# A change to a kernel

A Trainium2 kernel in raw Bass. Each change is traced through the code before it is run; then its result is given, and at the end why.

## The inputs

From the reference program:

~~~python
D_MODEL = 1024
BATCH = 1
SEQ = 256
DEPTH = 2
HEAD_DIM = 64
D_MIX = D_MODEL
NSA_HEADS = (D_MIX // 2) // HEAD_DIM
NSA_KV_HEADS = 2
NSA_GROUP = NSA_HEADS // NSA_KV_HEADS
CMP_LEN = 32
CMP_STRIDE = 16
CMP_HIDDEN = 256
SLC_BLOCK = 64
SLC_TOPK = 16
WINDOW = 512
WIN_BLOCK = 128
SEL_QBLOCK = 64
N_BRANCH = 3
CONV_CH = D_MIX // 4
CONV_K = 31
RET_HEADS = (D_MIX // 4) // HEAD_DIM
RET_CHUNK = 128
ROPE_BASE = 10000.0
D_FF = ((8 * D_MODEL // 3 + 255) // 256) * 256
N_EXPERTS = 8
TOP_K = 2
MOE_BLOCK = 256
NSA_Q_W = NSA_HEADS * HEAD_DIM
NSA_KV_W = NSA_KV_HEADS * HEAD_DIM
NSA_GATE_W = NSA_HEADS * N_BRANCH
RET_W = RET_HEADS * HEAD_DIM
IN_SPLITS = (NSA_Q_W, NSA_KV_W, NSA_KV_W, NSA_KV_W, NSA_KV_W, NSA_KV_W, NSA_KV_W, NSA_GATE_W, 2 * CONV_CH, RET_W, RET_W, RET_W, RET_W)
D_IN = NSA_Q_W + 6 * NSA_KV_W + NSA_GATE_W + 2 * CONV_CH + 4 * RET_W
NEG_INF = -1e30
FORCE_SCORE = 1e9
EPS = 1e-6
kernel_name = 'hybrid_nsa_conformer_retention_moe'
def setup_inputs(seed: int = 0) -> dict:
    key = jax.random.key(seed)
    ks = jax.random.split(key, 20)
    L = DEPTH
    ND = (DEPTH + 1) // 2
    NM = DEPTH // 2
    nrm = lambda k, shape, s: jax.random.normal(k, shape, jnp.float32) * s
    return {
        'x': nrm(ks[0], (BATCH, SEQ, D_MODEL), 1.0),
        'ln_attn': 1.0 + nrm(ks[1], (L, D_MODEL), 0.1),
        'w_in': nrm(ks[2], (L, D_MODEL, D_IN), D_MODEL ** -0.5),
        'cmp_pe': nrm(ks[3], (L, 2, CMP_LEN, HEAD_DIM), 0.1),
        'cmp_w1': nrm(ks[4], (L, 2, CMP_LEN * HEAD_DIM, CMP_HIDDEN), (CMP_LEN * HEAD_DIM) ** -0.5),
        'cmp_w2': nrm(ks[5], (L, 2, CMP_HIDDEN, HEAD_DIM), CMP_HIDDEN ** -0.5),
        'conv_w': nrm(ks[6], (L, CONV_K, CONV_CH), CONV_K ** -0.5),
        'conv_b': nrm(ks[7], (L, CONV_CH), 0.02),
        'conv_ln_g': 1.0 + nrm(ks[8], (L, CONV_CH), 0.1),
        'conv_ln_b': nrm(ks[9], (L, CONV_CH), 0.02),
        'conv_pw': nrm(ks[10], (L, CONV_CH, CONV_CH), CONV_CH ** -0.5),
        'ret_gn': 1.0 + nrm(ks[11], (L, RET_W), 0.1),
        'w_out': nrm(ks[12], (L, D_MIX, D_MODEL), D_MIX ** -0.5),
        'ln_ffn': 1.0 + nrm(ks[13], (L, D_MODEL), 0.1),
        'ffn_w13': nrm(ks[14], (ND, D_MODEL, 2 * D_FF), D_MODEL ** -0.5),
        'ffn_w2': nrm(ks[15], (ND, D_FF, D_MODEL), D_FF ** -0.5),
        'router': nrm(ks[16], (NM, D_MODEL, N_EXPERTS), D_MODEL ** -0.5),
        'moe_w13': nrm(ks[17], (NM, N_EXPERTS, D_MODEL, 2 * D_FF), D_MODEL ** -0.5),
        'moe_w2': nrm(ks[18], (NM, N_EXPERTS, D_FF, D_MODEL), D_FF ** -0.5),
        'ln_final': 1.0 + nrm(ks[19], (D_MODEL,), 0.1),
    }
def setup_inputs(seed=0):
    import zlib
    import numpy as np
    out = dict(_drawn_inputs(seed))
    spreads = {}
    factors = {'conv_ln_b': 3.084}
    for name, (base, spread) in spreads.items():
        noise = np.random.default_rng([zlib.crc32(name.encode()), seed]).standard_normal(out[name].shape)
        drawn = base * np.exp(spread * noise) if base else spread * noise
        out[name] = __import__('jax').numpy.asarray(drawn.astype(out[name].dtype))
    for name, factor in factors.items():
        out[name] = (out[name] * factor).astype(out[name].dtype)
    return out
~~~

## The kernel

This version passes the check below. Parts that the changes do not touch are left out, as marked.

~~~python
from contextlib import ExitStack
import numpy as np
import concourse.bass as bass
from concourse import mybir
F32 = mybir.dt.float32
F32R = mybir.dt.float32r
I32 = mybir.dt.int32
ALU = mybir.AluOpType
ACT = mybir.ActivationFunctionType
AX = mybir.AxisListType
P = 128
D = 1024
T = 256
NT = T // P
KD = D // P
DEPTH = 2
HD = 64
HEADS = 8
HPG = 4
CMP_STRIDE, CMP_LEN, CMP_HID = 16, 32, 256
NBLK = T // CMP_STRIDE - CMP_LEN // CMP_STRIDE + 1
CB = 16
CONV_CH, CONV_K = 256, 31
NC = CONV_CH // P
RET_HEADS = 4
D_FF = 2816
FC = 256
STEPS = D_FF // FC
EXPERTS = 8
SCALE = HD ** -0.5
NEG = -1e30
EPS, LN_EPS = 1e-6, 1e-5
ARENA = 22330
SLOTS = 3
SLOT = 6144
FFN_ITEM = KD * 2 * FC + (FC // P) * D
MIX_ITEMS = (KD * 768, KD * 768, KD * 536, KD * 768, 16 * CMP_HID + 2 * P, 16 * CMP_HID + 2 * HD + 2 * CONV_CH,
             KD * 512, KD * 512)
MIX_OFF = [sum(MIX_ITEMS[:n]) * P for n in range(len(MIX_ITEMS) + 1)]
MIX_FILLS = [len([m for m in range(len(MIX_ITEMS)) if m % SLOTS == s]) for s in range(SLOTS)]
FFN_FILLS = [len([m for m in range(STEPS) if m % SLOTS == s]) for s in range(SLOTS)]
CONSTS = {}
CONST_COLS = 0
# ... lines 44 to 48 left out
PARAMS = {}
PARAM_COLS = 0
# ... lines 51 to 54 left out
UNITS = [(br, g, i, c, n) for br in range(2) for g in range(2) for i, c, n in ((0, 0, 4), (1, 0, 2), (1, 2, 2))]
CONV_PARTS = 8
MIXER = (
# ... lines 58 to 67 left out
PSUM_GROUPS = {"norm": 4, "q": 1, "ks": 1, "score": 1, "kcv": 1, "cg": 1, "ca": 1, "probT": 1, "vsw": 1, "pv": 1,
# ... lines 69 to 71 left out
BANKS = 8
LAST_READ = (("ks", 0, 0), ("ca", 0, 0), ("rqk", 1, 0), ("rvg", 1, 0), ("cmpkv", 0, 0), ("conv_pw", 0, 0),
             ("out", 0, 1), ("out", 1, 1))
LAST_STEP = [max(j for j in range(STEPS) if j % SLOTS == s) for s in range(SLOTS)]
LAST_ITEM = [max(m for m in range(len(MIX_ITEMS)) if m % SLOTS == s) for s in range(SLOTS)]
GROUP = {}
# ... lines 78 to 83 left out
def spread(ap, axis, n):
    u = ap.unsqueeze(axis)
    shape = list(u.shape)
    shape[axis] = n
    return u.broadcast_to(shape)
def hybrid_trunk_kernel(nc, x_in, consts_in, params_in, mix_in, ffn_in, moe_in, router_in, final_in, out):
    with ExitStack() as ctx:
        def sb(name, shape, dt=F32):
            return ctx.enter_context(nc.sbuf_tensor(name, shape, dt))
        def sem(name):
            return ctx.enter_context(nc.semaphore(name))
        ps = ctx.enter_context(nc.psum_tensor("ps", [P, BANKS, 512], F32))
# ... lines 96 to 105 left out
        def arena_of():
            at = [0]
            def view(name, shape):
                n = int(np.prod(shape[1:]))
                v = arena[:, at[0]:at[0] + n]
                at[0] += n
                assert at[0] <= ARENA, (name, at[0])
                dims = " ".join(f"a{i}" for i in range(1, len(shape)))
                return v.rearrange(f"p ({dims}) -> p {dims}", **{f"a{i}": shape[i] for i in range(1, len(shape))})
            return view
# ... lines 116 to 159 left out
        gT = ffn("gT", [P, 3, FC // P, P])
        logit = ffn("logit", [P, NT, EXPERTS])
        rcmp = ffn("rcmp", [P, 3, NT, EXPERTS, EXPERTS])
        rwork = ffn("rwork", [P, 4, NT, EXPERTS])
        rmax = ffn("rmax", [P, 2, NT])
        sel = ffn("sel", [P, NT, EXPERTS + 1])
        gate = ffn("gate", [P, NT, EXPERTS + 1])
        rank = ffn("rank", [P, NT, EXPERTS + 1])
        cnt = ffn("cnt", [P, EXPERTS])
        cmx = ffn("cmx", [P, 1])
        over = sb("over", [P, 1], I32)
        pick = ffn("pick", [P, NT, P])
        spill = ffn("spill", [P, NT, P])
        spillT = ffn("spillT", [P, T])
        xeT = ffn("xeT", [P, KD, P])
        ye = ffn("ye", [P, 2, 512])
        res = xn
        bank_full = [sem(f"bank_full{b}") for b in range(BANKS)]
        bank_free = [sem(f"bank_free{b}") for b in range(BANKS)]
        slot_full = [sem(f"slot_full{s}") for s in range(SLOTS)]
        s_in = sem("s_in")
        s_x = sem("s_x")
        s_zero = sem("s_zero")
        s_ss = sem("s_ss")
        s_ms = sem("s_ms")
        s_root = sem("s_root")
        s_xn = sem("s_xn")
        s_amax = sem("s_amax")
        s_exp = sem("s_exp")
        s_cs2 = sem("s_cs2")
        s_cexp = sem("s_cexp")
        s_cprob = sem("s_cprob")
        s_conv = sem("s_conv")
        s_cvar = sem("s_cvar")
        s_croot = sem("s_croot")
        s_cln = sem("s_cln")
        s_rvar = sem("s_rvar")
        s_rroot = sem("s_rroot")
        s_ret = sem("s_ret")
        s_osum = sem("s_osum")
        v_done = sem("v_done")
        a_done = sem("a_done")
        s_up = sem("s_up")
        s_silu = sem("s_silu")
        s_gated = sem("s_gated")
        s_gtp = sem("s_gtp")
        s_gT = sem("s_gT")
        s_down = sem("s_down")
        s_dense = sem("s_dense")
        s_logit = sem("s_logit")
        s_lcopy = sem("s_lcopy")
        s_m1 = sem("s_m1")
        s_rexp = sem("s_rexp")
        s_sel = sem("s_sel")
        s_rankp = sem("s_rankp")
        s_over = sem("s_over")
        s_pick = sem("s_pick")
        s_spill = sem("s_spill")
        s_gather = sem("s_gather")
        s_xeT = sem("s_xeT")
        s_spt = sem("s_spt")
        s_sptc = sem("s_sptc")
        s_ye = sem("s_ye")
        s_scat = sem("s_scat")
        s_xadd = sem("s_xadd")
        s_res = sem("s_res")
        s_out = sem("s_out")
        def const(name, n=None):
            a, w = CONSTS[name]
            return cst[:, a:a + (n or w)]
        def param(l, name):
            a, w = PARAMS[name]
            return par[:, l, a:a + w]
        ident = const("ident")
        INPUTS = 5
        def bank(l, stage, k=0, j=0):
            return ps[:, GROUP[(l, stage, k, j)][0], :]
        def full(eng, l, stage, k=0, j=0):
            b, n = GROUP[(l, stage, k, j)]
            eng.wait_ge(bank_full[b], n)
        def freed(eng, l, stage, k=0, j=0):
            b, n = GROUP[(l, stage, k, j)]
            eng.wait_ge(bank_free[b], n)
        def is_full(ins, l, stage, k=0, j=0):
            ins.then_inc(bank_full[GROUP[(l, stage, k, j)][0]], 1)
        def is_free(ins, l, stage, k=0, j=0):
            ins.then_inc(bank_free[GROUP[(l, stage, k, j)][0]], 1)
        def mix_fill(l, m):
            s = m % SLOTS
            return l * (MIX_FILLS[s] + FFN_FILLS[s]) + m // SLOTS + 1
        def ffn_base(l, s):
            return l * (MIX_FILLS[s] + FFN_FILLS[s]) + MIX_FILLS[s]
        def item(m):
            return ring[:, m % SLOTS, 0:MIX_ITEMS[m]]
        block = ctx.enter_context(nc.Block())
        @block.sync
        def _(sp):
            sp.dma_start(x[:], x_in.rearrange("(i p) d -> p i d", p=P)).then_inc(s_x, 16)
            sp.dma_start(cst[:], consts_in).then_inc(s_in, 16)
            sp.dma_start(par[:], params_in).then_inc(s_in, 16)
            def ffn_items(l, u0, tiles, src):
                for j in range(STEPS):
                    s = j % SLOTS
                    if j >= SLOTS:
                        sp.wait_ge(s_down, u0 + tiles * (j - SLOTS + 1))
                    else:
                        full(sp, l, *LAST_READ[LAST_ITEM[s]])
                        if l:
                            sp.wait_ge(s_down, u0 - STEPS + LAST_STEP[s] + 1)
                    sp.dma_start(ring[:, s, :], src(j)).then_inc(slot_full[s], 16)
            for l in range(DEPTH):
                for m, n in enumerate(MIX_ITEMS):
                    s = m % SLOTS
                    if m >= SLOTS:
                        full(sp, l, *LAST_READ[m - SLOTS])
                    elif l:
                        sp.wait_ge(s_down, NT * (LAST_STEP[s] + 1))
                    src = mix_in[l, MIX_OFF[m]:MIX_OFF[m + 1]].rearrange("(p n) -> p n", p=P)
                    sp.dma_start(item(m), src).then_inc(slot_full[s], 16)
                    if l == 0 and m == 1:
                        sp.dma_start(router[:], router_in).then_inc(s_in, 16)
                        sp.dma_start(gfin[:], final_in).then_inc(s_in, 16)
                if l == 0:
                    ffn_items(0, 0, NT, lambda j: ffn_in[j])
                else:
                    with sp.Fori(0, EXPERTS) as e:
                        ffn_items(1, NT * STEPS + e * STEPS, 1, lambda j: moe_in[e * STEPS + j])
            sp.wait_ge(s_over, 1)
            more = sp.value_load(over[0:1, 0:1], min_val=0, max_val=1)
            with sp.If(more > 0):
                with sp.Fori(0, EXPERTS) as e:
                    ffn_items(1, NT * STEPS + (EXPERTS + e) * STEPS, 1, lambda j: moe_in[e * STEPS + j])
            for i in range(NT):
                sp.wait_ge(s_res, i + 1)
                sp.dma_start(out[i * P:(i + 1) * P, :], res[:, i, :]).then_inc(s_out, 16)
            sp.wait_ge(s_out, NT * 16)
        @block.tensor
        def _(pe):
            def mm(o, lhsT, rhs, first, last):
                return nc.tensor.matmul(o, lhsT, rhs, start=first, stop=last, skip_group_check=True)
            def flip(o, a):
                return nc.tensor.transpose(o, a, ident)
            def begin(l, stage, k=0, j=0):
                b, n = GROUP[(l, stage, k, j)]
                if n > 1:
                    pe.wait_ge(bank_free[b], n - 1)
                return ps[:, b, :]
            def landed(l, m):
                pe.wait_ge(slot_full[m % SLOTS], 16 * mix_fill(l, m))
            def width_major(o, m, width, col):
                w = item(m).rearrange("p (k n) -> p k n", k=KD)
                for k in range(KD):
                    last = mm(o, w[:, k, col:col + P], hT[:, k, :], k == 0, k == KD - 1)
                return last
            def token_major(o, m, i, col, n):
                w = item(m).rearrange("p (k n) -> p k n", k=KD)
                for k in range(KD):
                    last = mm(o, hT[:, k, i * P:(i + 1) * P], w[:, k, col:col + n], k == 0, k == KD - 1)
                return last
# ... lines 319 to 533 left out
            def up(b, i, s, lhsT, half):
                w = ring[:, s, 0:KD * 2 * FC].rearrange("p (k n) -> p k n", k=KD)
                for k in range(4 * half, 4 * half + 4):
                    last = mm(ps[:, b, :], lhsT[:, k, i * P:(i + 1) * P], w[:, k, :], k == 0, k == KD - 1)
                if half:
                    last.then_inc(s_up, 1)
            def turn(b, u):
                pe.wait_ge(s_gated, u + 1)
                if not isinstance(u, int) or u > 0:
                    pe.wait_ge(s_gT, u)
                for c in range(FC // P):
                    last = flip(ps[:, 3, c * P:(c + 1) * P], gated[:, b, c * P:(c + 1) * P])
                last.then_inc(s_gtp, 1)
            def down(b, u, s, y0, first, final):
                pe.wait_ge(s_gT, u + 1)
                w = ring[:, s, KD * 2 * FC:].rearrange("p (c n) -> p c n", c=FC // P)
                for c in range(FC // P):
                    for n in range(2):
                        last = mm(ps[:, y0 + n, :], gT[:, b, c, :], w[:, c, n * 512:(n + 1) * 512],
                                  first and c == 0, final and c == FC // P - 1)
                last.then_inc(s_down, 1)
            def steps(tiles, lhsT, u0, base, before_sums=None):
                def unit(j, g, i):
                    v = j * tiles + i
                    u = u0 + v + g * (SLOTS * tiles)
                    if i == 0:
                        pe.wait_ge(slot_full[j % SLOTS], 16 * (base[j % SLOTS] + (j // SLOTS + 1) + g))
                    if not isinstance(u, int) or u > 1:
                        pe.wait_ge(s_gated, u - 1)
                    up(v % 3, i, j % SLOTS, lhsT, 0)
                    if v:
                        turn((v - 1) % 3, u - 1)
                    up(v % 3, i, j % SLOTS, lhsT, 1)
                    if v == 1 and before_sums is not None:
                        before_sums()
                    if v:
                        jp, ip = divmod(v - 1, tiles)
                        down((v - 1) % 3, u - 1, jp % SLOTS, 4 + 2 * ip, jp == 0, False)
                for j in range(2):
                    for i in range(tiles):
                        unit(j, 0, i)
                with pe.Fori(0, (STEPS - 2) // SLOTS) as g:
                    for j in range(2, 2 + SLOTS):
                        for i in range(tiles):
                            unit(j, g, i)
            def last_down(tiles, u0):
                v = tiles * STEPS - 1
                turn(v % 3, u0 + v)
                down(v % 3, u0 + v, (STEPS - 1) % SLOTS, 4 + 2 * (tiles - 1), False, True)
            def dense():
                for q in range(4):
                    freed(pe, 0, "norm", 1, q)
                steps(NT, hT, 0, [ffn_base(0, s) for s in range(SLOTS)])
                last_down(NT, 0)
            def gather(n):
                pe.wait_ge(s_pick, n + 1)
                for half in range(2):
                    for q in range(4):
                        c = 4 * half + q
                        for i in range(NT):
                            last = mm(ps[:, 6 + half, q * P:(q + 1) * P], xn[:, i, c * P:(c + 1) * P],
                                      pick[:, i, :], i == 0, i == NT - 1)
                    last.then_inc(s_gather, 1)
            def experts(rnd):
                n0 = rnd * (EXPERTS + 1)
                if rnd:
                    pe.wait_ge(s_xadd, 4 * EXPERTS)
                gather(n0)
                with pe.Fori(0, EXPERTS) as e:
                    ex = e + rnd * EXPERTS
                    ue = NT * STEPS + ex * STEPS
                    pe.wait_ge(s_xeT, 2 * (n0 + e) + 2)
                    steps(1, xeT, ue, [ffn_base(1, s) + FFN_FILLS[s] * ex for s in range(SLOTS)],
                          lambda: pe.wait_ge(s_ye, 2 * ex))
                    pe.wait_ge(s_xadd, 4 * ex)
                    gather(n0 + e + 1)
                    last_down(1, ue)
                    pe.wait_ge(s_spill, ex + 1)
                    pe.wait_ge(s_gT, ue + STEPS)
                    for i in range(NT):
                        last = flip(ps[:, 3, i * P:(i + 1) * P], spill[:, i, :])
                    last.then_inc(s_spt, 1)
                    pe.wait_ge(s_sptc, ex + 1)
                    pe.wait_ge(s_xeT, 2 * (n0 + e) + 4)
                    for i in range(NT):
                        for n in range(2):
                            if i == 0:
                                pe.wait_ge(s_ye, 2 * ex + (n + 1))
                            else:
                                pe.wait_ge(s_xadd, 4 * ex + (n + 1))
                            mm(ps[:, 6 + n, :], spillT[:, i * P:(i + 1) * P], ye[:, n, :], True, True)\
                                .then_inc(s_scat, 1)
            pe.wait_ge(s_in, INPUTS * 16 - 16)
            mixer(0)
            dense()
            mixer(1)
            for q in range(4):
                freed(pe, 1, "norm", 1, q)
            for i in range(NT):
                for k in range(KD):
                    last = mm(ps[:, 0, i * EXPERTS:(i + 1) * EXPERTS], hT[:, k, i * P:(i + 1) * P], router[:, k, :],
                              k == 0, k == KD - 1)
            last.then_inc(s_logit, 1)
            pe.wait_ge(s_sel, 1)
            n = EXPERTS + 1
            mm(ps[:, 1, 0:n], const("before"), sel[:, 0, :], True, True)
            mm(ps[:, 1, n:2 * n], const("before"), sel[:, 1, :], True, False)
            mm(ps[:, 1, n:2 * n], const("ones"), sel[:, 0, :], False, True)
            mm(ps[:, 1, 2 * n:3 * n], const("ones"), sel[:, 0, :], True, False)
            mm(ps[:, 1, 2 * n:3 * n], const("ones"), sel[:, 1, :], False, True).then_inc(s_rankp, 1)
            pe.wait_ge(s_over, 1)
            experts(0)
            more = pe.value_load(over[0:1, 0:1], min_val=0, max_val=1)
            with pe.If(more > 0):
                experts(1)
        @block.scalar
        def _(act):
            A = nc.scalar.activation
            def rms_squares(n):
                for i in range(NT):
                    A(xn[:, i, :], x[:, i, :], ACT.Square, accum_out=stat[:, 0, i:i + 1]).then_inc(s_ss, 1)
                act.wait_ge(s_ms, n + 1)
                A(stat[:, 2, :], stat[:, 1, :], ACT.Sqrt).then_inc(s_root, 1)
            def mixer(l):
                for stage, k in MIXER:
                    if stage == "norm":
                        if k == 0 and l == 0:
                            act.wait_ge(s_x, 16)
                        elif k == 0:
                            act.wait_ge(s_dense, 4)
                        else:
                            for q in range(4):
                                freed(act, l, "out", q // 2, q % 2)
                        rms_squares(2 * l + k)
                    elif stage == "q":
                        full(act, l, stage, k)
                        is_free(A(qT[:, 2 * k:2 * k + 2, :], bank(l, stage, k).rearrange("p (c t) -> p c t", c=2),
                                  ACT.Copy), l, stage, k)
                    elif stage == "cg":
                        full(act, l, stage)
                        is_free(A(sig[:], bank(l, stage).rearrange("p (c t) -> p c t", c=NC), ACT.Sigmoid), l, stage)
                    elif stage == "vsw":
                        full(act, l, stage)
                        is_free(A(vv[:].rearrange("p i b g d -> p (i b g d)"), bank(l, stage), ACT.Copy), l, stage)
                    elif stage == "rvg":
                        full(act, l, stage, k)
                        o = bank(l, stage, k)
                        A(rv[:, k, :, :].rearrange("p h d -> p (h d)"), o[:, 0:256], ACT.Copy)
                        is_free(A(rgate[:, k, :, :].rearrange("p h d -> p (h d)"), o[:, 256:512], ACT.Silu),
                                l, stage, k)
                    elif stage == "gl":
                        full(act, l, stage)
                        is_free(A(gates[:].rearrange("p i h b -> p (i h b)"), bank(l, stage)[:, 0:NT * 24],
                                  ACT.Sigmoid), l, stage)
                    elif stage == "score":
                        br, g, i, c0, n = UNITS[k]
                        keys = (i + 1) * P
                        act.wait_ge(s_amax, l * len(UNITS) + k + 1)
# ... lines 692 to 728 left out
                    elif stage == "convT":
                        act.wait_ge(s_cvar, l + 1)
                        A(clst[:, 3, :], clst[:, 2, :], ACT.Sqrt).then_inc(s_croot, 1)
                    elif stage == "retnorm":
                        act.wait_ge(s_rvar, l + 1)
                        A(rst[:, 3, :, :], rst[:, 2, :, :], ACT.Sqrt).then_inc(s_rroot, 1)
                    elif stage == "convB":
                        full(act, l, stage)
                        g, b = param(l, "conv_g"), param(l, "conv_beta")
                        for c in range(NC):
                            last = A(cact[:, c, :], bank(l, stage)[:, c * T:(c + 1) * T], ACT.Silu,
                                     bias=b[:, c:c + 1], scale=g[:, c:c + 1])
                        is_free(last, l, stage)
                    elif stage == "attn_sum":
                        full(act, l, stage, k)
                        is_free(A(catT[:, 0:4, k * P:(k + 1) * P],
                                  bank(l, stage, k).rearrange("p (q t) -> p q t", q=4), ACT.Copy), l, stage, k)
                    elif stage in ("conv_pw", "retcat"):
                        full(act, l, stage)
                        m = 4 if stage == "conv_pw" else 6
                        is_free(A(catT[:, m:m + 2, :], bank(l, stage).rearrange("p (q t) -> p q t", q=2), ACT.Copy),
                                l, stage)
            def turned(b, u):
                if not isinstance(u, int) or u > 1:
                    act.wait_ge(s_down, u - 1)
                act.wait_ge(s_gtp, u + 1)
                A(gT[:, b, :, :], ps[:, 3, 0:FC].rearrange("p (c t) -> p c t", c=FC // P), ACT.Copy)\
                    .then_inc(s_gT, 1)
            def steps(tiles, u0):
                def unit(j, g, i):
                    v = j * tiles + i
                    u = u0 + v + g * (SLOTS * tiles)
                    if v:
                        turned((v - 1) % 3, u - 1)
                    if not isinstance(u, int) or u > 1:
                        act.wait_ge(s_gated, u - 1)
                    act.wait_ge(s_up, u + 1)
                    A(silu[:, v % 3, :], ps[:, v % 3, 0:FC], ACT.Silu).then_inc(s_silu, 1)
                for j in range(2):
                    for i in range(tiles):
                        unit(j, 0, i)
                with act.Fori(0, (STEPS - 2) // SLOTS) as g:
                    for j in range(2, 2 + SLOTS):
                        for i in range(tiles):
                            unit(j, g, i)
            def dense():
                steps(NT, 0)
                turned((NT * STEPS - 1) % 3, NT * STEPS - 1)
            def experts(rnd):
                n0 = rnd * (EXPERTS + 1)
                def picked(n):
                    for half in range(2):
                        act.wait_ge(s_gather, 2 * n + (half + 1))
                        for q in range(4):
                            c = 4 * half + q
                            last = A(xeT[:, c, :], ps[:, 6 + half, q * P:(q + 1) * P], ACT.Copy,
                                     scale=param(1, "ln_ffn")[:, c:c + 1])
                        last.then_inc(s_xeT, 1)
                picked(n0)
                with act.Fori(0, EXPERTS) as e:
                    ex = e + rnd * EXPERTS
                    ue = NT * STEPS + ex * STEPS
                    steps(1, ue)
                    picked(n0 + e + 1)
                    turned((STEPS - 1) % 3, ue + STEPS - 1)
                    act.wait_ge(s_spt, ex + 1)
                    A(spillT[:], ps[:, 3, 0:T], ACT.Copy).then_inc(s_sptc, 1)
                    act.wait_ge(s_down, ue + STEPS)
                    if rnd:
                        act.wait_ge(s_scat, 4 * EXPERTS)
                    act.wait_ge(s_scat, 4 * ex)
                    A(ye[:, 0, :], ps[:, 4, :], ACT.Copy).then_inc(s_ye, 1)
                    A(ye[:, 1, :], ps[:, 5, :], ACT.Copy).then_inc(s_ye, 1)
            act.wait_ge(s_in, INPUTS * 16 - 16)
            mixer(0)
            dense()
            mixer(1)
            act.wait_ge(s_m1, 2)
            A(rwork[:, 1, :, :], rwork[:, 0, :, :], ACT.Exp).then_inc(s_rexp, 1)
            act.wait_ge(s_over, 1)
            experts(0)
            more = act.value_load(over[0:1, 0:1], min_val=0, max_val=1)
            with act.If(more > 0):
                experts(1)
            act.wait_ge(s_xadd, 4 * EXPERTS)
            rms_squares(2 * DEPTH)
        @block.vector
        def _(dve):
            V = nc.vector
            made = [0]
            def link(ins):
                made[0] += 1
                ins.then_inc(v_done, 1)
                dve.wait_ge(v_done, made[0])
            def rms_apply(n, gain=None):
                dve.wait_ge(s_ss, NT * (n + 1))
                V.tensor_scalar(stat[:, 1, :], stat[:, 0, :], 1.0 / D, EPS, ALU.mult, ALU.add).then_inc(s_ms, 1)
                dve.wait_ge(s_root, n + 1)
                link(V.reciprocal(stat[:, 3, :], stat[:, 2, :]))
                if gain is None:
                    for i in range(NT):
                        V.tensor_scalar(xn[:, i, :], x[:, i, :], stat[:, 3, i:i + 1], None, ALU.mult)\
                            .then_inc(s_xn, 1)
                else:
                    for i in range(NT):
                        V.scalar_tensor_tensor(out=res[:, i, :], in0=x[:, i, :], scalar=stat[:, 3, i:i + 1],
                                               in1=gain, op0=ALU.mult, op1=ALU.mult).then_inc(s_res, 1)
            def conv_part(l, part):
                w = param(l, "conv_w").rearrange("p (c k) -> p c k", c=NC)
                b = param(l, "conv_b")
                taps = range(part * CONV_K // CONV_PARTS, (part + 1) * CONV_K // CONV_PARTS)
                for k in taps:
                    for c in range(NC):
                        win = hc[:, c, k:k + T]
                        o = cacc[:, (CONV_K - 1 - k) % 2, c, :]
                        if k == 0:
                            ins = V.tensor_scalar(o, win, w[:, c, 0:1], b[:, c:c + 1], ALU.mult, ALU.add)
                        else:
                            ins = V.scalar_tensor_tensor(out=o, in0=win, scalar=w[:, c, k:k + 1],
                                                         in1=cacc[:, (CONV_K - k) % 2, c, :], op0=ALU.mult,
                                                         op1=ALU.add)
                    if k == CONV_K - 1:
                        ins.then_inc(s_conv, 1)
                    else:
                        link(ins)
            def mixer(l):
                for stage, k in MIXER:
                    if stage == "norm":
                        rms_apply(2 * l + k)
                        gain = param(l, "ln_attn" if k == 0 else "ln_ffn")
                        for q in range(4):
                            i, half = divmod(q, 2)
                            full(dve, l, stage, k, q)
                            is_free(V.tensor_tensor(hT[:, 4 * half:4 * half + 4, i * P:(i + 1) * P],
                                                    bank(l, stage, k, q).rearrange("p (c t) -> p c t", c=4),
                                                    spread(gain[:, 4 * half:4 * half + 4], 2, P), ALU.mult),
                                    l, stage, k, q)
                    elif stage == "ks":
                        full(dve, l, stage)
                        is_free(V.tensor_copy(kT[:], bank(l, stage).rearrange("p (c t) -> p c t", c=2)), l, stage)
                    elif stage == "kcv":
                        full(dve, l, stage)
                        src = bank(l, stage).rearrange("p (v c j r) -> p v j c r", v=2, c=CB, j=8, r=2)
                        pe_ = param(l, "pe").rearrange("p (v h j) -> p v h j", v=2, h=2)
                        for g in range(2):
                            for r in range(2):
                                for hi in range(2):
                                    lo = r * HD
                                    for v in range(2):
                                        last = V.tensor_tensor(
# ... lines 879 to 1019 left out
            def steps(tiles, u0):
                def unit(j, g, i):
                    v = j * tiles + i
                    u = u0 + v + g * (SLOTS * tiles)
                    if not isinstance(u, int) or u > 1:
                        dve.wait_ge(s_gtp, u - 1)
                    dve.wait_ge(s_silu, u + 1)
                    V.tensor_tensor(gated[:, v % 3, :], ps[:, v % 3, FC:2 * FC], silu[:, v % 3, :], ALU.mult)\
                        .then_inc(s_gated, 1)
                for j in range(2):
                    for i in range(tiles):
                        unit(j, 0, i)
                with dve.Fori(0, (STEPS - 2) // SLOTS) as g:
                    for j in range(2, 2 + SLOTS):
                        for i in range(tiles):
                            unit(j, g, i)
            def dense():
                steps(NT, 0)
                dve.wait_ge(s_down, NT * STEPS)
                for i in range(NT):
                    for n in range(2):
                        xs = x[:, i, n * 512:(n + 1) * 512]
                        V.tensor_tensor(xs, ps[:, 4 + 2 * i + n, :], xs, ALU.add).then_inc(s_dense, 1)
            def routing():
                dve.wait_ge(s_logit, 1)
                lg = logit
                V.memset(sel[:], 0.0)
                V.memset(gate[:], 0.0)
                link(V.tensor_copy(lg[:], ps[:, 0, 0:NT * EXPERTS].rearrange("p (i e) -> p i e", i=NT)))
                tie = const("earlier").rearrange("p (e f) -> p e f", e=EXPERTS)
                for i in range(NT):
                    mine, other = spread(lg[:, i, :], 2, EXPERTS), spread(lg[:, i, :], 1, EXPERTS)
                    V.tensor_tensor(rcmp[:, 0, i, :, :], other, mine, ALU.is_gt)
                    link(V.tensor_tensor(rcmp[:, 1, i, :, :], other, mine, ALU.is_equal))
                    link(V.tensor_tensor(rcmp[:, 2, i, :, :], rcmp[:, 1, i, :, :], tie, ALU.mult))
                    link(V.tensor_tensor(rcmp[:, 0, i, :, :], rcmp[:, 0, i, :, :], rcmp[:, 2, i, :, :], ALU.add))
                link(V.tensor_reduce(rwork[:, 3, :, :], rcmp[:, 0, :, :, :], AX.X, ALU.add))
                link(V.tensor_reduce(rmax[:, 0, :], lg[:], AX.X, ALU.max))
                V.tensor_scalar(sel[:, :, 0:EXPERTS], rwork[:, 3, :, :], 1.5, None, ALU.is_lt).then_inc(s_sel, 1)
                for i in range(NT):
                    V.tensor_scalar(rwork[:, 0, i, :], lg[:, i, :], rmax[:, 0, i:i + 1], None, ALU.subtract)\
                        .then_inc(s_m1, 1)
                dve.wait_ge(s_sel, 1)
                dve.wait_ge(s_rexp, 1)
                link(V.tensor_tensor(rwork[:, 2, :, :], rwork[:, 1, :, :], sel[:, :, 0:EXPERTS], ALU.mult))
                link(V.tensor_reduce(rmax[:, 1, :], rwork[:, 2, :, :], AX.X, ALU.add))
                link(V.reciprocal(rmax[:, 0, :], rmax[:, 1, :]))
                link(V.tensor_tensor(gate[:, :, 0:EXPERTS], rwork[:, 2, :, :], spread(rmax[:, 0, :], 2, EXPERTS),
                                     ALU.mult))
                dve.wait_ge(s_rankp, 1)
                n = EXPERTS + 1
                V.tensor_copy(rank[:], ps[:, 1, 0:2 * n].rearrange("p (i e) -> p i e", i=NT))
                link(V.tensor_reduce(cmx[:], ps[:, 1, 2 * n:2 * n + EXPERTS], AX.X, ALU.max))
                V.tensor_scalar(over[:], cmx[:], P + 0.5, None, ALU.is_gt).then_inc(s_over, 1)
                dve.wait_ge(s_over, 1)
            def experts(rnd):
                n0 = rnd * (EXPERTS + 1)
                slots = const("slot").rearrange("p (r s) -> p r s", r=NT)[:, rnd, :]
                def picks(dst, by, e, done):
                    for i in range(NT):
                        last = V.tensor_scalar(dst[:, i, :], slots, rank[:, i, bass.ds(e, 1)], by[:, i, bass.ds(e, 1)],
                                               ALU.is_equal, ALU.mult)
                    last.then_inc(done, 1)
                if rnd:
                    dve.wait_ge(s_gather, 2 * n0)
                picks(pick, sel, 0, s_pick)
                with dve.Fori(0, EXPERTS) as e:
                    ex = e + rnd * EXPERTS
                    dve.wait_ge(s_gather, 2 * (n0 + e) + 2)
                    picks(pick, sel, e + 1, s_pick)
                    dve.wait_ge(s_spt, ex)
                    picks(spill, gate, e, s_spill)
                    steps(1, NT * STEPS + ex * STEPS)
                    for i in range(NT):
                        for n in range(2):
                            dve.wait_ge(s_scat, 4 * ex + (2 * i + n + 1))
                            xs = x[:, i, n * 512:(n + 1) * 512]
                            V.tensor_tensor(xs, ps[:, 6 + n, :], xs, ALU.add).then_inc(s_xadd, 1)
            V.memset(hc[:], 0.0)
            link(V.memset(blocks[:], 0.0))
            dve.wait_ge(s_in, INPUTS * 16 - 16)
            mixer(0)
            dense()
            mixer(1)
            routing()
            experts(0)
            more = dve.value_load(over[0:1, 0:1], min_val=0, max_val=1)
            with dve.If(more > 0):
                experts(1)
            rms_apply(2 * DEPTH, gain=gfin[:])
        @block.gpsimd
        def _(pool):
            pass
def _constants():
    c = np.zeros((P, CONST_COLS), np.float32)
    def put(name, v):
        a, n = CONSTS[name]
        c[:, a:a + n] = np.asarray(v, np.float32).reshape(P, n)
    p = np.arange(P)
    put("ident", np.eye(P))
    put("causal", np.where(p[None, :] <= p[:, None], 0.0, NEG))
    tok = p[:, None, None] + P * np.arange(NT)[None, :, None]
    blk = np.arange(CB)[None, None, :]
    seen = (blk * CMP_STRIDE + CMP_LEN - 1 <= tok) & (blk < NBLK)
    put("cmp_add", np.where(seen, 0.0, NEG))
    put("cmp_keep", seen)
    put("head_block", p[:, None] // CB == np.arange(HEADS)[None, :])
    half = HD // 2
    inv = np.float32(10000.0) ** (-np.arange(half, dtype=np.float32) / np.float32(half))
    ang = (tok.astype(np.float32) * inv[None, None, :]).astype(np.float32)
    put("cos", np.concatenate([np.cos(ang), np.cos(ang)], -1))
    put("sin", np.concatenate([-np.sin(ang), np.sin(ang)], -1))
    lg = np.log1p(-np.exp2(-5.0 - np.arange(RET_HEADS)))
    rel = np.arange(T)[None, None, :] - p[:, None, None]
    put("decay", np.where(rel >= 0, np.exp(np.maximum(rel, 0) * lg[None, :, None]) * SCALE, 0.0))
    put("before", p[:, None] < p[None, :])
    put("ones", np.ones((P, P)))
    put("slot", np.broadcast_to(np.arange(NT * P)[None, :], (P, NT * P)))
    e = np.arange(EXPERTS)
    put("earlier", np.broadcast_to((e[None, :] < e[:, None])[None], (P, EXPERTS, EXPERTS)))
    return c
def _by_partition(w, k):
    return w.reshape(k, P, -1).transpose(1, 0, 2)
def _layout(a):
    f = {n: np.asarray(v) for n, v in a.items()}
    q = [np.r_[c * HD:(c + 1) * HD, (4 + c) * HD:(5 + c) * HD] for c in range(HPG)]
    at = lambda s, n: np.arange(s, s + n)
    kc, vc, ks, vs, kw, vw = (at(512 + n * 128, 128) for n in range(6))
    gl, conv = at(1280, 24), at(1304, 512)
    rq, rk, rv, rg = (at(1816 + n * 256, 256) for n in range(4))
    cols = [np.concatenate(q + [ks, kw]), np.concatenate([kc, vc, conv]), np.concatenate([vs, vw, gl, rk]),
            np.concatenate([rq, rv, rg])]
    mix, params = [], []
    for l in range(DEPTH):
        parts = [_by_partition(f["w_in"][l][:, c], KD) for c in cols]
        w1 = [_by_partition(f["cmp_w1"][l, v], 16) for v in range(2)]
        w2 = [_by_partition(f["cmp_w2"][l, v], 2) for v in range(2)]
        pw = _by_partition(f["conv_pw"][l], NC)
        flat = lambda *z: np.concatenate([y.reshape(P, -1) for y in z], axis=1)
        parts.append(flat(w1[0], np.concatenate([w2[0], w2[0]], axis=2)))
        parts.append(flat(w1[1], w2[1], pw))
        wo = _by_partition(f["w_out"][l], KD)
        parts += [wo[:, :, :512], wo[:, :, 512:]]
        mix.append(np.concatenate([np.ascontiguousarray(z).reshape(-1) for z in parts]))
        wide = lambda v: v.reshape(-1, P).T
        pe = f["cmp_pe"][l].reshape(2, 16, P).transpose(2, 0, 1).reshape(P, 32)
        cw = f["conv_w"][l].T.reshape(NC, P, CONV_K).transpose(1, 0, 2).reshape(P, -1)
        params.append(np.concatenate([
            wide(f["ln_attn"][l]), wide(f["ln_ffn"][l]), pe, cw, wide(f["conv_b"][l]), wide(f["conv_ln_g"][l]),
            wide(f["conv_ln_b"][l]), np.broadcast_to(f["ret_gn"][l][None], (P, RET_HEADS * HD))], axis=1))
    def ffn(w13, w2):
        n = w13.shape[0]
        up = w13.reshape(n, KD, P, 2, STEPS, FC).transpose(0, 4, 2, 1, 3, 5).reshape(n, STEPS, P, -1)
        down = w2.reshape(n, STEPS, FC // P, P, D).transpose(0, 1, 3, 2, 4).reshape(n, STEPS, P, -1)
        return np.concatenate([up, down], axis=3).reshape(n * STEPS, P, FFN_ITEM)
# ... lines 1175 to 1180 left out
_ORDER = ["x_in", "consts_in", "params_in", "mix_in", "ffn_in", "moe_in", "router_in", "final_in"]
def kernel(**inputs):
    import concourse.bacc as _bacc
    from concourse.bass_utils import run_bass_kernel_spmd as _run
    nc = _bacc.Bacc("TRN2", target_bir_lowering=False, num_devices=1)
    arrays = _layout(inputs)
    args = [nc.dram_tensor(n, arrays[n].shape, F32, kind="ExternalInput").ap() for n in _ORDER]
    args.append(nc.dram_tensor("out_0", (T, D), F32, kind="ExternalOutput").ap())
    hybrid_trunk_kernel(nc, *args)
    r = _run(nc, [arrays], core_ids=[0])
    return r.results[0]["out_0"].reshape(1, T, D)
~~~

## The check

Each version is built for the chip and then run in the instruction-level simulator with its race detector on. The run must end, and the outputs must be finite and agree with the reference within bounds. A version can fail by a data race, a semaphore race, a deadlock, NaN or inf, wrong values, a read of memory that it has not written, or a refusal by the build. The simulator fills memory that was never written with NaN and refuses most reads of bytes that still belong to an earlier tile.

## Change 1, to the kernel above

~~~diff
--- before.py
+++ after.py
@@ -222,6 +222,7 @@
         s_ye = sem("s_ye")
         s_scat = sem("s_scat")
         s_xadd = sem("s_xadd")
+        s_last = sem("s_last")
         s_res = sem("s_res")
         s_out = sem("s_out")
         def const(name, n=None):
@@ -231,7 +232,7 @@
             a, w = PARAMS[name]
             return par[:, l, a:a + w]
         ident = const("ident")
-        INPUTS = 5
+        INPUTS = 4
         def bank(l, stage, k=0, j=0):
             return ps[:, GROUP[(l, stage, k, j)][0], :]
         def full(eng, l, stage, k=0, j=0):
@@ -597,15 +598,15 @@
             def experts(rnd):
                 n0 = rnd * (EXPERTS + 1)
                 if rnd:
-                    pe.wait_ge(s_xadd, 4 * EXPERTS)
+                    pe.wait_ge(s_xadd, 4 * EXPERTS + 1)
                 gather(n0)
                 with pe.Fori(0, EXPERTS) as e:
                     ex = e + rnd * EXPERTS
                     ue = NT * STEPS + ex * STEPS
                     pe.wait_ge(s_xeT, 2 * (n0 + e) + 2)
                     steps(1, xeT, ue, [ffn_base(1, s) + FFN_FILLS[s] * ex for s in range(SLOTS)],
-                          lambda: pe.wait_ge(s_ye, 2 * ex))
-                    pe.wait_ge(s_xadd, 4 * ex)
+                          lambda: pe.wait_ge(s_ye, 2 * ex + 1))
+                    pe.wait_ge(s_xadd, 4 * ex + 1)
                     gather(n0 + e + 1)
                     last_down(1, ue)
                     pe.wait_ge(s_spill, ex + 1)
@@ -618,12 +619,14 @@
                     for i in range(NT):
                         for n in range(2):
                             if i == 0:
-                                pe.wait_ge(s_ye, 2 * ex + (n + 1))
+                                pe.wait_ge(s_ye, 2 * ex + (n + 2))
                             else:
-                                pe.wait_ge(s_xadd, 4 * ex + (n + 1))
+                                pe.wait_ge(s_xadd, 4 * ex + (n + 2))
                             mm(ps[:, 6 + n, :], spillT[:, i * P:(i + 1) * P], ye[:, n, :], True, True)\
                                 .then_inc(s_scat, 1)
-            pe.wait_ge(s_in, INPUTS * 16 - 16)
+            for s in (s_scat, s_spt):
+                pe.nop().then_inc(s, 1)
+            pe.wait_ge(s_in, INPUTS * 16)
             mixer(0)
             dense()
             mixer(1)
@@ -791,15 +794,14 @@
                     steps(1, ue)
                     picked(n0 + e + 1)
                     turned((STEPS - 1) % 3, ue + STEPS - 1)
-                    act.wait_ge(s_spt, ex + 1)
+                    act.wait_ge(s_spt, ex + 2)
                     A(spillT[:], ps[:, 3, 0:T], ACT.Copy).then_inc(s_sptc, 1)
                     act.wait_ge(s_down, ue + STEPS)
-                    if rnd:
-                        act.wait_ge(s_scat, 4 * EXPERTS)
-                    act.wait_ge(s_scat, 4 * ex)
+                    act.wait_ge(s_scat, 4 * ex + 1)
                     A(ye[:, 0, :], ps[:, 4, :], ACT.Copy).then_inc(s_ye, 1)
                     A(ye[:, 1, :], ps[:, 5, :], ACT.Copy).then_inc(s_ye, 1)
-            act.wait_ge(s_in, INPUTS * 16 - 16)
+            act.nop().then_inc(s_ye, 1)
+            act.wait_ge(s_in, INPUTS * 16)
             mixer(0)
             dense()
             mixer(1)
@@ -810,7 +812,7 @@
             more = act.value_load(over[0:1, 0:1], min_val=0, max_val=1)
             with act.If(more > 0):
                 experts(1)
-            act.wait_ge(s_xadd, 4 * EXPERTS)
+            act.wait_ge(s_last, 1)
             rms_squares(2 * DEPTH)
         @block.vector
         def _(dve):
@@ -1087,17 +1089,19 @@
                     ex = e + rnd * EXPERTS
                     dve.wait_ge(s_gather, 2 * (n0 + e) + 2)
                     picks(pick, sel, e + 1, s_pick)
-                    dve.wait_ge(s_spt, ex)
+                    dve.wait_ge(s_spt, ex + 1)
                     picks(spill, gate, e, s_spill)
                     steps(1, NT * STEPS + ex * STEPS)
                     for i in range(NT):
                         for n in range(2):
-                            dve.wait_ge(s_scat, 4 * ex + (2 * i + n + 1))
+                            dve.wait_ge(s_scat, 4 * ex + (2 * i + n + 2))
                             xs = x[:, i, n * 512:(n + 1) * 512]
                             V.tensor_tensor(xs, ps[:, 6 + n, :], xs, ALU.add).then_inc(s_xadd, 1)
+                dve.wait_ge(s_xadd, 4 * EXPERTS * (rnd + 1) + 1)
+            dve.nop().then_inc(s_xadd, 1)
             V.memset(hc[:], 0.0)
             link(V.memset(blocks[:], 0.0))
-            dve.wait_ge(s_in, INPUTS * 16 - 16)
+            dve.wait_ge(s_in, INPUTS * 16)
             mixer(0)
             dense()
             mixer(1)
@@ -1106,6 +1110,7 @@
             more = dve.value_load(over[0:1, 0:1], min_val=0, max_val=1)
             with dve.If(more > 0):
                 experts(1)
+            dve.nop().then_inc(s_last, 1)
             rms_apply(2 * DEPTH, gain=gfin[:])
         @block.gpsimd
         def _(pool):
~~~

### Trace

**Step 1. The hunks in order.**
1. A new semaphore `s_last` is allocated.
2. `INPUTS` goes from 5 to 4.
3. PE `experts`: the round-1 entry wait, the `before_sums` wait and the wait before `gather` each gain one (`s_xadd`, `s_ye`, `s_xadd`).
4. PE scatter waits on `s_ye` and `s_xadd` gain one. PE starts with two nops that increment `s_scat` and `s_spt`. The `s_in` wait becomes `INPUTS * 16`.
5. ACT `experts`: `s_spt` and `s_scat` waits gain one, and the `if rnd` wait on `s_scat` goes. ACT starts with a nop on `s_ye`. The `s_in` wait is reworded.
6. ACT tail: the wait on `s_xadd` becomes `s_last >= 1`.
7. DVE `experts`: `s_spt` and `s_scat` waits gain one, and a wait on `s_xadd` follows the loop. DVE starts with a nop on `s_xadd`. The `s_in` wait is reworded.
8. DVE tail: a nop increments `s_last` before the final `rms_apply`.

No buffer, bank or shape changes.

**Step 2. `s_in`.** Do the waits still equal the total? The sync block increments it by 16 for `cst`, `par`, `router` and `gfin`, giving 64. The old wait was 5*16-16 = 64; the new one is 4*16 = 64. The `x` load uses `s_x`. The third and fourth DMAs are issued after ring item 1, which needs no compute. The Trainium skill (DMA: Bandwidth & Descriptors) says only the full increment shows the data landed; 64 is reached only when all four are complete. The numbers are identical.

**Step 3. `s_scat`.** Values are now 1 from the nop, plus four per expert. Waiters:
- ACT before writing `ye`: `4 * ex + 1`. At ex=0 this is 1, met by the nop. At ex=3 it is 13 = 1+12, all scatters of experts 0 to 2. At ex=7 it is 29 = 1+28.
- DVE adds: `4 * ex + (2 * i + n + 2)`. At ex=0 these are 2, 3, 4, 5, for the first to fourth scatter. At ex=7 they are 30 to 33, and the total is 33.

Could the nop's early increment let a DVE add run before its matmul? The first add needs 2, which requires the first scatter matmul. A nop may fire before earlier engine work finishes, but nothing precedes this one on PE. All increments come from PE, and the Trainium skill (TensorE) says matmuls complete in program order. Each value names one increment.

**Step 4. The removed wait in round 1.** `act.wait_ge(s_scat, 4 * EXPERTS)` asked for 32 old-scale counts. In round 1, `ex = e + 8`, so the remaining wait at e=0 is 33, which is the same 32 scatters plus the nop. Later trips ask for more. The removed wait is implied by `act.wait_ge(s_scat, 4 * ex + 1)`.

**Step 5. `s_spt`.** PE increments once by nop and once per expert after the flips. ACT waits `ex + 2`: 2 at ex=0, 9 at ex=7, exactly that expert's flip. DVE waits `ex + 1` before rewriting `spill`: 1 at ex=0, met by the nop; 8 at ex=7, meaning seven flips are done. Does some other reader keep an old count? `s_sptc` and `s_spill` have their own increments, on ACT and DVE, with unchanged waits of `ex + 1`. No waiter is left on the old scale.

**Step 6. `s_ye`.** ACT adds one at the start and two per expert. PE `before_sums` runs at v==1 with `2 * ex + 1`: 1 at ex=0, by the nop; 15 at ex=7, meaning banks 4 and 5 of all previous experts have been copied out. The first `down` of that expert, with `start` set into banks 4 and 5, comes after it in `unit`. The scatter with i=0 waits `2 * ex + (n + 2)`: 2 and 3 at ex=0, the two copies; 16 and 17 at ex=7, out of a total of 17. So the scatter never reads `ye` on the strength of the nop.

**Step 7. `s_xadd`.** DVE adds one at the start and four per expert. PE before the gather into banks 6 and 7 waits `4 * ex + 1`: 1 at ex=0, 29 at ex=7. PE with i=1 waits `4 * ex + (n + 2)`: 2 and 3 at ex=0, the adds that drained bank 6 and then bank 7. The round-1 entry wait, 33, equals the total of round 0. The new DVE wait is indented at the level of the `Fori`, so it runs once after the loop: 32*(0+1)+1 = 33, and 65 in round 1. Both are reached, because every add has already been issued by that same queue. No circular wait appears: the adds need only scatters, and scatters need `ye` and earlier adds.

**Step 8. `s_last` and reading `x`.** ACT `rms_squares(2 * DEPTH)` reads `x` that DVE wrote. Is a nop's increment a safe signal here? The Trainium skill (PSUM) warns that a trailing nop may fire before earlier engine instructions complete. Here the queue first passes `dve.wait_ge(s_xadd, 4 * EXPERTS * (rnd + 1) + 1)`, whose counts are attached to the adds themselves. The separate wait before the nop plays the same role as the one in `link`, so when `s_last` rises all 32 adds have completed. If round 1 is taken, the wait for 65 lies within it, before the nop. The old ACT wait of 32 did not cover round-1 adds; this chain does.

**Step 9. `xn` rewritten by ACT at the tail.** PE gathers read `xn`. The last gather, `n0 + 8`, was awaited by ACT itself in `picked`, through `s_gather`. DVE then writes `res`, the same buffer, only after `s_root`, which follows the Squares. That write is ordered on the ACT side as before.

**Step 10. Tail deadlock question.** DVE increments `s_last` before `rms_apply` waits on `s_ss`; ACT waits on `s_last` first, then raises `s_ss`. The order is one-way.

**Step 11. Names, limits and unseen lines.** `for s in (s_scat, s_spt)` binds `s` in the tensor function. The printed `up` and `down` take `s` as a parameter, and the comprehensions bind their own, so nothing captures it. The semaphores printed number 19 in lists plus 47 single ones, now 67 in all, below the 256 on the core, of which some are reserved. A nop has no operands to be illegal. Parts of `mixer` and `_layout` are left out; no claim is made about them, and the diff touches none of their lines.

**Step 12. Weighing.** Every shifted wait has an initial increment on the one engine that raises that semaphore, and each count resolves to the same producer as before. The riskiest access is the ACT read of `x` after `s_last`; it is closed by DVE's wait for 33 after the loop. No data race, double-met wait or hang was found, and arithmetic is unchanged. The version is expected to pass; the residual doubt is over how the builder or detector treats the nop increments.

Verdict before the run: it passes the check (chance of passing: 91 in 100).

### Result

The version passed the check.

## Why change 1 passed

A near version failed with a data race:

~~~text
RaceCondition: Single-core race (core 0)
READ(x) without proper synchronization with prior op WRITE(x) which is DVE instruction #624, but this READ is only synchronized with DVE instructions through #623.
Prior Instruction I-4166 : DVE TensorTensor wait:S[s_scat]>=R[DVE_tmp_4163] out=[dt.float32@x_set+1024:[[2048, 128], [1, 512]]] in=[dt.float32@ps_set+3072:[[4096, 128], [1, 512]], dt.float32@x_set+1024:[[2048, 128], [1, 512]]] op=AluOpType.add  update:S[s_xadd]++1
[cut]
~~~

From that version to this one:

~~~diff
--- before.py
+++ after.py
@@ -1098,4 +1098,5 @@
                             xs = x[:, i, n * 512:(n + 1) * 512]
                             V.tensor_tensor(xs, ps[:, 6 + n, :], xs, ALU.add).then_inc(s_xadd, 1)
+                dve.wait_ge(s_xadd, 4 * EXPERTS * (rnd + 1) + 1)
             dve.nop().then_inc(s_xadd, 1)
             V.memset(hc[:], 0.0)
~~~

The riskiest access is the final ACT read of `x`. `act.wait_ge(s_last, 1)` replaces a wait on adds, and `s_last` is raised by `dve.nop().then_inc(s_last, 1)`. By the Trainium skill (PSUM) a nop is no completion signal: it may fire while earlier engine work is in flight. That rule decides the case.

`dve.wait_ge(s_xadd, 4 * EXPERTS * (rnd + 1) + 1)` keeps it right. Each add raises `s_xadd` on completion, so 33 (one nop plus 32 adds) holds the nop until all adds are done; 65 does so in round 1. The old ACT wait of 32 gave this for round 0 directly.

The near version lacks only that wait. Its message names add I-4166, DVE #624: PS offset 3072 is bank 6 (6 x 512), and `x` offset 1024 is `i` = 1, `n` = 0. The reader is synchronized only through #623. The unnamed reader is likely the ACT Square of `x[:, 1, :]`. #623 is likely the add for `i` = 0, `n` = 1: the last scatter waits for that add, and DVE waits for that scatter, so the nop orders no later add.

The other shifted waits each match one nop on the engine that raises the semaphore.

On a chip. No chip run of this version is shown, and a pass in the simulator leaves that open.

The trace in hindsight. The forecast was right. Step 8 decided it: it saw that the nop alone is unsafe and that "the queue first passes" the wait on `s_xadd`, which is the line whose absence made the near version race. Recounted: `s_in` 64, `s_scat` and `s_xadd` 33 after round 0, `s_ye` 17, semaphores 19 + 48 = 67; all agree. 

The result settles step 12's doubt over the nop increments for the builder and the detector. Step 11 rightly made no claim about left-out lines. Whether this run took round 1 is not shown, so the value 65 rests on the code alone.

To carry over. When a wait on an engine instruction's own increments is replaced by a semaphore raised from a nop, check that the nop's queue first waits for the completion count of the last producing instruction, or passes an explicit drain behind it, in every round.
